# A change to a kernel

A Trainium2 kernel in raw Bass. Each change is traced through the code before it is run; then its result is given, and at the end why.

## The inputs

From the reference program:

~~~python
D_MODEL = 1024
BATCH = 1
SEQ = 256
DEPTH = 2
DEC_BATCH = 8
DEC_SEQ = 4
PAST_LEN = 1024
PAGE_SIZE = 128
N_EVEN = (DEPTH + 1) // 2
N_ODD = DEPTH // 2
A_WIDTH = D_MODEL // 2
A_GROUPS = 8
CHUNK = 128
B_WIDTH = D_MODEL // 2
CONV_W = 31
C_HEADS = 16
KV_GROUPS = 4
HEAD_DIM = D_MODEL // C_HEADS
HPG = C_HEADS // KV_GROUPS
CMP_BLOCK = 32
CMP_STRIDE = 16
CMP_HID = 2 * HEAD_DIM
SEL_BLOCK = 64
N_SEL = 16
WINDOW = 512
WIN_Q_BLOCK = 128
SEL_Q_BLOCK = 32
N_BUCKETS = 32
MAX_DIST = 128
SCALE = HEAD_DIM ** -0.5
D_FF = ((8 * D_MODEL // 3 + 127) // 128) * 128
EPS = 1e-6
NEG = -1e30
FORCE = 1e6
kernel_name = 'hybrid_gmlp_conformer_nsa_step'
~~~

The reference program's inputs, by name, type and shape:

~~~text
x_prompt: float32 [1, 256, 1024]
x_sample: float32 [8, 4, 1024]
c_prompt: float32 [1, 1024]
c_sample: float32 [8, 1024]
cache_cmp_kv: float32 [80, 128, 1, 2, 4, 64]
cache_sel_kv: float32 [80, 128, 1, 2, 4, 64]
page_table: int32 [8, 8]
state_win_kv: float32 [1, 8, 512, 2, 4, 64]
state_conv: float32 [1, 8, 30, 512]
ada_w: float32 [2, 1024, 9216]
ada_b: float32 [2, 9216]
norm_g: float32 [2, 3, 1024]
ffn_w1: float32 [2, 2, 1024, 5632]
ffn_w2: float32 [2, 2, 2816, 1024]
even_w_in: float32 [1, 1024, 2048]
even_w_out: float32 [1, 1024, 1024]
gmlp_v_g: float32 [1, 512]
gmlp_ws: float32 [1, 8, 128, 128]
gmlp_bs: float32 [1, 8, 128]
conv_w: float32 [1, 31, 512]
conv_b: float32 [1, 512]
conv_ln_g: float32 [1, 512]
conv_ln_b: float32 [1, 512]
nsa_w_in: float32 [1, 1024, 2608]
nsa_w_out: float32 [1, 1024, 1024]
q_norm_g: float32 [1, 64]
k_norm_g: float32 [1, 64]
cmp_pe: float32 [1, 2, 32, 64]
cmp_w1: float32 [1, 2, 2048, 128]
cmp_w2: float32 [1, 2, 128, 64]
rel_bias: float32 [32, 16]
~~~

## The kernel

This version passes the check below. Parts that the changes do not touch are left out, as marked.

~~~python
import math
from contextlib import ExitStack
import numpy as np
import concourse.bass as bass
import concourse.mybir as mybir
F32 = mybir.dt.float32
F32R = mybir.dt.float32r
I32 = mybir.dt.int32
ALU = mybir.AluOpType
ACT = mybir.ActivationFunctionType
AX = mybir.AxisListType
P = 128
D = 1024
KD = D // P
NP_, NB, NT = 256, 8, 4
NS = NB * NT
# ... lines 17 to 20 left out
AW = 512
# ... lines 22 to 25 left out
UW = 256
# ... lines 27 to 31 left out
NCMP_S, NCMP_P = 63, 15
# ... lines 33 to 42 left out
ADA_UNITS = 3 * D // UW
# ... lines 44 to 49 left out
C_ID, C_BD, C_UP, C_BLK, C_GRP, C_HALF = 0, 128, 256, 384, 416, 544
C_OH, C_NEW, C_WIN, C_J = 546, 546 + 224, 546 + 224 + 128, 546 + 224 + 132
C_ANTI = C_J + 14
C_COLS = C_ANTI + P
# ... lines 54 to 90 left out
def emit(nc, a, out):
    with ExitStack() as ctx:
        at = [nc.sbuf_base + (-nc.sbuf_base) % 64]
        def sb(name, shape, dt=F32, where=None):
            size = int(np.prod(shape[1:])) * 4
            spot = where if where is not None else at
            h = nc.alloc_sbuf_tensor_at(name, shape, dt, offset=spot[0])
            spot[0] += size + (-size) % 64
            assert spot[0] <= nc.sbuf_usable_end, (name, spot[0])
            return h
        def sem(name):
            return ctx.enter_context(nc.semaphore(name))
        ps = ctx.enter_context(nc.psum_tensor("ps", [P, 8, 512], F32))
        const = sb("const", [P, C_COLS])
# ... lines 105 to 128 left out
        spot = [base]
# ... lines 130 to 133 left out
        spot = [base]
        xin = sb("xin", [P, 3, D], where=spot)
        rows = sb("rows", [P, 5, P], where=spot)
        spot = [base + (KF + 2) * T * 8 + 256]
        wT = sb("wT", [P, 8, P], where=spot)
        wS = sb("wS", [NS, 8, NS], where=spot)
        bsT = sb("bsT", [P, 4, P], where=spot)
        cS = sb("cS", [P, 4, NB, 34], where=spot)
        wsn = sb("wsn", [P, 8, P], where=spot)
        stn = sb("stn", [120, 2, AW], where=spot)
        vns = sb("vns", [NS, AW], where=spot)
        cst = sb("cst", [NS, 2, AW], where=spot)
        spot = [base]
# ... lines 147 to 154 left out
        spot = [base]
# ... lines 156 to 160 left out
        biasc = sb("biasc", [P, 64], where=spot)
        bnew = sb("bnew", [P, 4, NS], where=spot)
        gN = sb("gN", [P, 2, 48], where=spot)
# ... lines 164 to 170 stand in the diff
        assert spot[0] <= base + LATE_AT, spot[0] - base
        spot = [base + LATE_AT]
        gw = sb("gw", [P, KD, 48], where=spot)
# ... lines 174 to 193 left out
        kss = sb("kss", [NCMP_S, 12], where=d_spot)
        e_spot = [reuse]
        KS = [sb(f"KS{i}", [P, 528], where=e_spot) for i in range(2)]
# ... lines 197 to 203 stand in the diff
        kr = [sb(f"kr{i}", [P, 12, 256], where=f_spot) for i in range(2)]
        vr = [sb(f"vr{i}", [P, 12, 256], where=f_spot) for i in range(2)]
        assert f_spot[0] <= nc.sbuf_usable_end
        spot = [ada_at]
        w1c = sb("w1c", [P, 2, 16, P], where=spot)
        spot = [ada_at]
        S = sb("S", [P, 1664], where=spot)
        PTs = sb("PTs", [P, 15, P], where=spot)
        spot = [h_at]
        craw = [sb(f"craw{i}", [P, 4, 2, 256], where=spot) for i in range(2)]
        kcn = sb("kcn", [NCMP_S, 4, 2, HD], where=spot)
        assert spot[0] <= h_at + 8 * KD * T
        spot = [h_at]
        Ur = sb("Ur", [P, 16, 256], where=spot)
        spot = [h_at]
# ... lines 219 to 222 left out
        spot = [tmp_at]
        vcn = sb("vcn", [NCMP_S, NB, 4, HD], where=spot)
        hid = sb("hid", [P, 4, NCMP_S], where=spot)
        mix_landed = sem("mix_landed")
        const_landed, setup_landed = sem("const_landed"), sem("setup_landed")
        credits = sem("credits")
        ones_ready = sem("ones_ready")
        rows_turned = sem("rows_turned")
        vecs_ready = sem("vecs_ready")
        cT_ready = sem("cT_ready")
        x_turned = sem("x_turned")
        x_ready = sem("x_ready")
        raw_landed = [sem(f"raw_landed{s}") for s in range(2)]
        hi_done, lo_done, unit_used = sem("hi_done"), sem("lo_done"), sem("unit_used")
# ... lines 237 to 240 left out
        var_ready, std_ready = sem("var_ready"), sem("std_ready")
# ... lines 242 to 244 left out
        ws_turned, ws_ready, st_turned = sem("ws_turned"), sem("ws_ready"), sem("st_turned")
# ... lines 246 to 265 left out
        group_ready, scored, negmax, exped, scaled, p_turned, pt_ready, pc_ready, o_summed, o_taken = (
            sem(n) for n in ("group_ready", "scored", "negmax", "exped", "scaled", "p_turned", "pt_ready",
# ... lines 268 to 282 left out
        MIX_LANDED = 16 * (4 + NT * NB)
        ident = const[:, C_ID:C_ID + P]
# ... lines 285 to 291 left out
        uses, count = [0, 0], {}
        order = [0] + [x for f in range(4) for x in (ADA_IN_W1[f], ADA_IN_W2[f]) if x is not None]
        previous = [None, None]
        before = {}
        n = 0
        for third in order:
            for u in range(ADA_UNITS):
# ... lines 299 to 301 left out
                count[third, u] = 16 * uses[s]
                before[third, u] = previous[s]
                previous[s] = n
# ... lines 305 to 310 stand in the diff
            eng.sem_inc(passed[name], 1)
        block = ctx.enter_context(nc.Block())
        @block.sync
        def _(sp):
            sp.dma_start(const[:, :], a["consts"]).then_inc(const_landed, 16)
            def send(n, parity, src, k, at_=0):
# ... lines 317 to 326 left out
            def ffn(f):
                base = FFN_BASE[f]
                t1, t2 = ADA_IN_W1[f], ADA_IN_W2[f]
                with sp.Fori(0, HALF_PAIRS) as j:
                    send(base + 2 * j, 0, w1v[f][:, :, bass.ds(j * UW, UW)], KD)
# ... lines 332 to 356 left out
            def odd():
# ... lines 358 to 364 left out
                sp.wait_ge(ada_used, 6 * ADA_UNITS)
# ... lines 366 to 401 left out
        def _(pool):
# ... lines 403 to 491 left out
            pool.memset(ones[:, :], 1.0).then_inc(ones_ready, 1)
            pool.memset(cT[:, :, :], 0.0).then_inc(ones_ready, 1)
            pool.memset(rows[:, :, :], 0.0).then_inc(ones_ready, 1)
            pool.wait_ge(ones_ready, 3)
# ... lines 496 to 502 left out
            pool.dma_start(rows[0:KD, 4, :], a["c_prompt"].rearrange("b (c p) -> (b c) p", p=P)).then_inc(setup_landed, 16)
            pool.dma_start(rows[KD:KD * NC, 4, :], a["c_sample"].rearrange("b (c p) -> (b c) p", p=P)).then_inc(setup_landed, 16)
            pool.dma_start(xin[:, 0:2, :], a["x_prompt"][0].rearrange("(t p) d -> p t d", p=P)).then_inc(setup_landed, 16)
            pool.dma_start(xin[0:NS, 2, :], a["x_sample"].rearrange("b t d -> (b t) d")).then_inc(setup_landed, 16)
            pool.dma_start(wsn[:, :, :], a["gmlp_ws"][0].rearrange("g t s -> t g s")).then_inc(mix_landed, 16)
            for h in range(2):
                src = a["gmlp_bs"][0, h:8:2, :].rearrange("(i g) t -> i g t", i=1).to_broadcast([64, 4, P])
                pool.dma_start(bsT[64 * h:64 * h + 64, :, :], src).then_inc(mix_landed, 16)
            pool.dma_start(stn[:, :, :], a["state_conv"][0].rearrange("(h b) w c -> (b w) h c", h=2)).then_inc(mix_landed, 16)
            pool.dma_start(ptab[:, :], a["page_table"].rearrange("(i b) j -> i (b j)", i=1)).then_inc(table_landed, 16)
            pool.memset(wS[:, :, :], 0.0).then_inc(ones_ready, 1)
            pool.wait_ge(ones_ready, 4)
            with nc.allow_non_contiguous_dma(reason="eight 4 x 4 blocks for each group"):
                for b in range(NB):
                    for t in range(NT):
                        pool.dma_start(wS[NT * b:NT * b + NT, :, NT * b + t],
                                       a["gmlp_ws"][0, :, t, 0:NT].rearrange("g s -> s g")).then_inc(mix_landed, 16)
# ... lines 520 to 539 left out
        def _(act):
            def split(n, parity):
                act.wait_ge(raw_landed[parity], (n - parity) * 8 + 16)
                act.wait_ge(unit_used, n + 1)
                nc.scalar.activation(wH[parity][:, :], raw[parity][:, :], ACT.Copy).then_inc(hi_done, 1)
            def take_ada(third, n):
                act.wait_ge(ada_used, n + 1)
                act.wait_ge(ada_turned, n + 1)
                nc.scalar.activation(mpart[:, :], ps[:, 6, 0:UW], ACT.Copy).then_inc(mpart_ready, 1)
            def ffn(f):
                base = FFN_BASE[f]
                t1, t2 = ADA_IN_W1[f], ADA_IN_W2[f]
                with act.Fori(0, HALF_PAIRS) as j:
# ... lines 553 to 561 left out
                    nc.scalar.activation(hidH[:, bass.ds(2 * j, 2), :], th[:, :, :], ACT.Copy).then_inc(hidhi_done, 1)
# ... lines 563 to 583 left out
            def norm(k):
                act.wait_ge(var_ready, STAT_OF[k] + 1)
                nc.scalar.activation(rowt[:, 1, :], rowt[:, 0, :], ACT.Sqrt).then_inc(std_ready, 1)
                for h in range(2):
                    act.wait_ge(y_ready, 2 * k + h + 1)
                    nc.scalar.activation(hH[:, 4 * h:4 * h + 4, :], tmp[:, 4 * h:4 * h + 4, :], ACT.Copy).then_inc(hhi_done, 1)
            def even():
# ... lines 591 to 603 left out
                act.wait_ge(var_ready, STAT_V + 1)
# ... lines 605 to 608 left out
                for t in range(2):
                    act.wait_ge(v_turned, t + 1)
                    nc.scalar.activation(vn[:, t, :], ps[:, 4 + t, :], ACT.Copy).then_inc(vn_ready, 1)
                act.wait_ge(v_turned, 3)
                nc.scalar.activation(vns[:, :], ps[0:NS, 6, :], ACT.Copy).then_inc(vn_ready, 1)
                act.wait_ge(mix_ready, 1)
                nc.scalar.activation(hH[:, 0:4, :], tmp[:, 0:4, :], ACT.Copy).then_inc(mixhi_done, 1)
                act.wait_ge(glu_turned, 1)
                nc.scalar.activation(cst[0:30, 0, :], ps[0:30, 4, :], ACT.Copy).then_inc(cst_ready, 1)
                nc.scalar.activation(cst[:, 1, :], ps[0:NS, 5, :], ACT.Copy).then_inc(cst_ready, 1)
                act.wait_ge(centred, 1)
                nc.scalar.activation(tmp[:, 4:8, :], acc[:, :, :], ACT.Square).then_inc(csq_done, 1)
                act.wait_ge(var_ready, STAT_LN + 1)
# ... lines 622 to 627 left out
                nc.scalar.activation(hH[:, 4:8, :], tmp[:, 4:8, :], ACT.Copy).then_inc(mixhi_done, 1)
# ... lines 629 to 635 left out
            def odd():
                act.wait_ge(gates_summed, 1)
                nc.scalar.activation(gT[:, :], ps[0:48, 6, 0:T], ACT.Sigmoid).then_inc(gate_ready, 1)
                with act.Fori(0, 5) as i:
                    for u in range(2):
                        act.wait_ge(unit_used, IN1 + 2 * i + u + 3)
                        split(IN1 + 2 * i + u + 2, u)
                        nc.scalar.activation(zT[:, bass.ds(4 * i + 2 * u, 2), :], ps[:, 2 * u:2 * u + 2, 0:T], ACT.Copy).then_inc(z_done, 1)
                for t in range(3):
                    act.wait_ge(kv_turned, t + 1)
                    b = 3 * (t % 2)
                    if t < 2:
                        nc.scalar.activation(kvn[:, t, :], ps[:, b:b + 3, :].rearrange("p b n -> p (b n)"), ACT.Copy).then_inc(kv_rows, 1)
                    else:
                        nc.scalar.activation(kvs[:, :], ps[0:NS, b:b + 3, :].rearrange("p b n -> p (b n)"), ACT.Copy).then_inc(kv_rows, 1)
# ... lines 651 to 661 left out
                nc.scalar.activation(peT[:, :], ps[:, 5, 0:32], ACT.Copy).then_inc(pe_copied, 1)
                act.wait_ge(peb_summed, 1)
                nc.scalar.activation(peb[:, :], ps[:, 5, 32:34], ACT.Copy).then_inc(peb_ready, 1)
                act.wait_ge(bias_summed, 1)
                nc.scalar.activation(bias[:, 0:896], ps[:, 6, 160:161].to_broadcast([P, 896]), ACT.Copy).then_inc(bias_ready, 1)
                nc.scalar.activation(bias[:, 896:1056], ps[:, 6, 0:160], ACT.Copy).then_inc(bias_ready, 1)
                nc.scalar.activation(biasc[:, 0:NCMP_S], ps[:, 6, 161:224], ACT.Copy).then_inc(bias_ready, 1)
                def take_pairs(b, v, done):
                    for n in (0, 2):
                        act.wait_ge(cre_turned, 8 * b + 4 * v + n + 5)
                        act.wait_ge(chid_summed, done)
                        nc.scalar.activation(XTs[v][:, :, P * n:P * n + P], ps[:, n, :].rearrange("p (g q) -> p g q", g=4),
                                             ACT.Copy).then_inc(xta_ready, 1)
# ... lines 675 to 683 left out
                def compressed(s, v, n, V, turned, K, ahead=None):
# ... lines 685 to 692 left out
                    if v == 1:
                        nc.scalar.activation(V, rows_, ACT.Copy).then_inc(ckv_taken, 1)
                    else:
# ... lines 696 to 699 left out
                        nc.scalar.activation(K, ps[:, 6, 0:512 if n == NCMP_P else 256].rearrange("p (g n) -> p g n", n=128)[:, :, 0:n],
                                             ACT.Copy).then_inc(kc_ready, 1)
# ... lines 702 to 705 left out
                with act.Fori(0, NB - 1) as b:
                    step(b, 0, False)
                    step(b, 1, False)
# ... lines 709 to 719 stand in the diff
                                                   accum_out=smallP[:, sl, 1, br:br + 1])
                    ins.then_inc(exped, 1)
                def turned_out(r, G):
# ... lines 723 to 734 stand in the diff
                    nc.scalar.activation(S[:, 1600:1663], S[:, 1600:1663], ACT.Exp, bias=smallS[:, 0:1],
                                         accum_out=smallS[:, 1:2]).then_inc(s_cexp, 1)
                    for b2 in range(2):
# ... lines 738 to 743 left out
                        for k in range(6):
                            act.wait_ge(kt_turned, 12 * i + 6 * b2 + k + 13)
                            nc.scalar.activation(KT[:, k // 3, 512 * (k % 3):512 * (k % 3) + 512], ps[:, 4 + k % 2, :], ACT.Copy).then_inc(kt_ready, 1)
# ... lines 747 to 749 left out
                    for k in range(4):
                        act.wait_ge(s_pturned, 4 * i + k + 1)
                        rows_, n = (P, 4) if k < 3 else (64, 3)
                        if k < 3:
                            nc.scalar.activation(PTs[:, 4 * k:4 * k + 4, :], ps[:, 4 + k % 2, :].rearrange("p (n q) -> p n q", n=4), ACT.Copy).then_inc(s_pready, 1)
                        else:
                            nc.scalar.activation(PTs[0:NS, 12:14, :], ps[0:NS, 5, 0:256].rearrange("p (n q) -> p n q", n=2), ACT.Copy).then_inc(s_pready, 1)
                            nc.scalar.activation(PTs[0:NCMP_S, 14, :], ps[0:NCMP_S, 5, 256:384], ACT.Copy).then_inc(s_pready, 1)
                act.wait_ge(s_done, 4)
                for h in range(2):
                    nc.scalar.activation(hH[:, 4 * h:4 * h + 4, :], zT[:, 4 * h:4 * h + 4, :], ACT.Copy).then_inc(ohi_done, 1)
                out_stage(OUT1, 4)
            def results():
                for t in range(3):
# ... lines 764 to 766 left out
                    nc.scalar.activation(xin[0:n, t, :], ps[0:n, b:b + 2, :].rearrange("p b n -> p (b n)"), ACT.Copy).then_inc(y_rows, 1)
            act.sem_inc(exped, 2)
            act.sem_inc(pt_ready, 2)
# ... lines 770 to 773 left out
            act.wait_ge(ones_ready, 3)
            nc.scalar.activation(cT[:, :, 0:NC], ps[:, 4, 0:KD * NC].rearrange("p (i k) -> p k i", k=KD), ACT.Silu).then_inc(cT_ready, 1)
            for c in range(KD):
                act.wait_ge(x_turned, c + 1)
                nc.scalar.activation(xT[:, c, :], ps[:, c % 4, 0:T], ACT.Copy).then_inc(x_ready, 1)
            act.wait_ge(x_ready, KD)
# ... lines 780 to 799 left out
        def _(dve):
            seen = [0]
            def link(ins):
# ... lines 803 to 815 left out
            def lower(n, parity):
                dve.wait_ge(hi_done, n + 1)
                nc.vector.tensor_tensor(wL[parity][:, :], raw[parity][:, :], wH[parity][:, :].bitcast(F32),
                                        ALU.subtract).then_inc(lo_done, 1)
            def finish_ada(third, u, n, ln):
                dve.wait_ge(ada_turned, n + 2)
                ln(nc.vector.tensor_reduce(msum[:, :, :],
                                           ps[:, 7, 0:256].rearrange("p (c j i) -> p c i j", c=2, j=4)[:, :, 0:NC, :],
                                           AX.X, ALU.add))
                bias = vecA[:, bass.ds(third * 24 + 2 * u, 2)].rearrange("p (c i) -> p c i", i=1).to_broadcast([P, 2, NC])
                dst = adaT[:, third, bass.ds(2 * u, 2), :]
                nc.vector.tensor_tensor(dst, msum[:, :, :], bias, ALU.add).then_inc(ada_done, 1)
            def pair_update(third, q, banks, n_last, ln):
                dve.wait_ge(unit_used, n_last + 3)
                g = adaT[:, third, :, :]
                for t in range(2):
                    x = xT[:, bass.ds(2 * q + t, 1), :]
                    ins = nc.vector.scalar_tensor_tensor(out=x[:, 0, 0:NP_], in0=ps[:, banks + t, 0:NP_],
# ... lines 834 to 840 left out
            def norm(k, ffn_gate):
                l, part = divmod(k, 3)
                A = adaT[:, k, :, :]
                dve.wait_ge(ms_ready, STAT_OF[k] + 1)
                nc.vector.tensor_scalar(rowt[:, 0, :], ps[:, 7, 0:T], 1.0 / D, EPS, ALU.mult, ALU.add).then_inc(var_ready, 1)
                dve.wait_ge(ada_done, ADA_UNITS * (k + 1) + 1)
                g = vecB[:, (3 * l + part) * 8:(3 * l + part) * 8 + 8].rearrange("p (c i) -> p c i", i=1).to_broadcast([P, KD, NC])
                nc.vector.scalar_tensor_tensor(out=gs[:, :, :], in0=A[:, 8:16, :], scalar=1.0, in1=g, op0=ALU.add, op1=ALU.mult)
                if ffn_gate:
                    nc.vector.tensor_scalar(A[:, 16:24, :], A[:, 16:24, :], 0.5, None, ALU.mult)
                dve.wait_ge(std_ready, STAT_OF[k] + 1)
                link(nc.vector.reciprocal(rowt[:, 2, :], rowt[:, 1, :]))
                for h in range(2):
                    c0, c1 = 4 * h, 4 * h + 4
                    y = tmp[:, c0:c1, :]
                    r = rowt[:, 2:3, :].to_broadcast([P, 4, T])
                    link(nc.vector.tensor_tensor(y, xT[:, c0:c1, :], r, ALU.mult))
                    for c in range(c0, c1):
                        nc.vector.tensor_scalar(tmp[:, c, 0:NP_], tmp[:, c, 0:NP_], gs[:, c, 0:1], A[:, c, 0:1],
                                                ALU.mult, ALU.add)
                    ys = y[:, :, NP_:T].rearrange("p c (b t) -> p c b t", t=NT)
                    wide = lambda v: v.rearrange("p c (b t) -> p c b t", t=1).to_broadcast([P, 4, NB, NT])
                    link(nc.vector.tensor_tensor(ys, ys, wide(gs[:, c0:c1, 1:NC]), ALU.mult))
                    nc.vector.tensor_tensor(ys, ys, wide(A[:, c0:c1, 1:NC]), ALU.add).then_inc(y_ready, 1)
                for h in range(2):
                    dve.wait_ge(hhi_done, 2 * k + h + 1)
                    nc.vector.tensor_tensor(hL[:, 4 * h:4 * h + 4, :], tmp[:, 4 * h:4 * h + 4, :],
                                            hH[:, 4 * h:4 * h + 4, :].bitcast(F32), ALU.subtract).then_inc(h_ready, 1)
# ... lines 869 to 911 left out
            def root(r, scale):
                dve.wait_ge(ms_ready, r + 1)
                nc.vector.tensor_scalar(rowt[:, 0, :], ps[:, 7, 0:T], scale, EPS, ALU.mult, ALU.add).then_inc(var_ready, 1)
                dve.wait_ge(std_ready, r + 1)
                link(nc.vector.reciprocal(rowt[:, 2, :], rowt[:, 1, :]))
            def even():
# ... lines 918 to 935 left out
                dve.wait_ge(vecs_ready, 4)
# ... lines 937 to 969 left out
                nc.vector.tensor_tensor(acc[:, :, :], acc[:, :, :], rowt[:, 2:3, :].to_broadcast([P, 4, T]), ALU.subtract).then_inc(centred, 1)
                root(STAT_LN, 1.0 / AW)
                nc.vector.tensor_tensor(acc[:, :, :], acc[:, :, :], rowt[:, 2:3, :].to_broadcast([P, 4, T]), ALU.mult).then_inc(ln_ready, 1)
# ... lines 973 to 982 left out
            def odd():
# ... lines 984 to 991 left out
                for pair in range(4):
                    tok = gcon[:, G_TOK + NS * pair:G_TOK + NS * pair + NS].rearrange("p (i t) -> p i t", i=1).to_broadcast([P, 3, NS])
                    ins = nc.vector.tensor_tensor(gm[:, pair, :, :], ps[:, 6, 128:224].rearrange("p (b t) -> p b t", b=3), tok, ALU.mult)
                link(ins)
                nc.vector.tensor_reduce(gR[:, :, :], gm[:, :, :, :], AX.X, ALU.add).then_inc(gates_ready, 1)
                for m in range(3):
# ... lines 998 to 1005 left out
                    else:
                        for h in range(2):
                            z = zT[:, 12 + 4 * h:14 + 4 * h, :]
                            ins = nc.vector.tensor_tensor(z, z, tmp[:, 4 + 2 * h:6 + 2 * h, :], ALU.mult)
# ... lines 1010 to 1021 left out
                def key_norm(turned, s, n, copies, ln):
# ... lines 1023 to 1028 left out
                    for i in range(copies):
                        dst = kcn[0:n, :, i, :] if copies == 2 else kcn[0:n, 0:2, :, :].rearrange("p a b d -> p (a b) d")
                        ins = nc.vector.tensor_tensor(dst, ps[0:n, 5, 0:256].rearrange("p (g d) -> p g d", g=4), r, ALU.mult)
# ... lines 1032 to 1045 left out
                key_norm(0, 0, NCMP_P, 2, link)
# ... lines 1047 to 1049 left out
                    step(b, 0, False, ln)
                    step(b, 1, False, ln)
                    ln.end()
# ... lines 1053 to 1067 stand in the diff
                    ln(nc.vector.tensor_scalar(f, smallP[:, sl, 1, :], 1e-30, None, ALU.max))
                    ln(nc.vector.reciprocal(f, f))
                    gate = gN[:, t, :].rearrange("p (b h) -> p b h", b=3)[:, :, bass.ds(8 * G + 2 * (r // 4) + r % 2, 1)].rearrange("p b i -> p (b i)")
                    ln(nc.vector.tensor_tensor(f, f, gate, ALU.mult))
                    for br, (c0, c1) in enumerate(((0, ncmp), (16, 16 + nk), (272, 272 + nk))):
                        ins = nc.vector.tensor_scalar(Pp[sl][:, c0:c1], Pp[sl][:, c0:c1], f[:, br:br + 1], None, ALU.mult)
                    ins.then_inc(scaled, 1)
                def turned_out(r, G):
                    t, sl = r // 2 % 2, r % 2
# ... lines 1077 to 1083 stand in the diff
                    dve.wait_ge(o_summed, 16 * G + r + 3)
                    nc.vector.tensor_copy(zT[half, bass.ds(4 * G + 2 * gp + chunk, 1), P * t:P * t + P],
                                          ps[half, 7, 0:P].rearrange("p (i q) -> p i q", i=1)).then_inc(o_taken, 1)
                dve.wait_ge(gates_ready, 1)
# ... lines 1088 to 1096 stand in the diff
                            take(r - 1, G)
                    take(15, G)
                    ln.end()
                col = lambda c, n=1: smallS[:, c:c + n]
                with dve.Fori(0, 4) as i:
# ... lines 1102 to 1107 left out
                    ln(nc.vector.tensor_reduce(col(9), sc, AX.X, ALU.max))
# ... lines 1109 to 1115 left out
                    ln(nc.vector.tensor_reduce(E, quad[:, :, 1:4], AX.X, ALU.add))
# ... lines 1117 to 1172 left out
            dve.sem_inc(pc_ready, 2)
# ... lines 1174 to 1181 left out
            dve.sem_inc(ada_done, 1)
            dve.wait_ge(rows_turned, 5)
            nc.vector.tensor_copy(vecA[:, 0:P], ps[:, 5, 0:P]).then_inc(vecs_ready, 1)
# ... lines 1185 to 1201 stand in the diff
            lower(0, 0)
            lower(1, 1)
# ... lines 1204 to 1209 stand in the diff
            norm(3, True)
            ffn(2)
            norm(4, False)
            odd()
            norm(5, True)
            ffn(3)
        @block.tensor
        def _(pe):
# ... lines 1218 to 1230 left out
            def ada_unit(third, u, n, landed):
                pe.wait_ge(ada_landed[ada_slot[third, u]], landed)
                pe.wait_ge(mpart_ready, n + 1)
                for i in range(2):
                    for j in range(4):
                        k = 2 * j + i
                        mm = nc.tensor.matmul(ps[32 * j:32 * j + 32, 6, 0:UW], cT[:, k, :], ada[ada_slot[third, u]][:, k, :],
                                              start=(i == 0), stop=(i == 1), skip_group_check=True)
                mm.then_inc(ada_used, 1)
            def turn_ada(n):
                pe.wait_ge(mpart_ready, n + 2)
                pe.wait_ge(ada_done, n + 1)
                for c in range(2):
                    mm = nc.tensor.transpose(ps[:, 7, c * P:c * P + P], mpart[:, c * P:c * P + P], ident)
                mm.then_inc(ada_turned, 1)
            def sum_squares(k):
                pe.wait_ge(sq_done, 4 * (k + 1))
                pe.wait_ge(ada_done, 1 + ADA_UNITS * ADA_BEFORE_NORM[k])
                for c in range(KD):
                    mm = nc.tensor.matmul(ps[:, 7, 0:T], ones[:, :], tmp[:, c, :], start=(c == 0), stop=(c == KD - 1))
                mm.then_inc(ms_ready, 1)
            def ffn(f):
# ... lines 1253 to 1267 left out
                def pair(q, banks):
                    n = base + KF + 4 * q
                    pe.wait_ge(xupd_done, 4 * PAIR_STAGE[f] + q + 1)
                    for u in range(4):
                        pe.wait_ge(hid_done, HALF_PAIRS * (f + 1) + (1 if u == 3 else 0))
                        unit(n + u, u % 2, banks, W2CUT[u], W2CUT[u + 1], hidH, hidL, u == 0, u == 3)
                        if t2 is not None:
                            if u > 0:
                                turn_ada(first_ada[t2] + 3 * q + u - 1)
                            if u < 3:
                                per = 32 if u != 1 else 16
                                ada_unit(t2, u, first_ada[t2] + 3 * q + u, count[t2, u] + per * q)
                if t1 is not None:
                    turn_ada(first_ada[t1] + ADA_UNITS - 1)
# ... lines 1282 to 1284 left out
            def even():
                def project(i):
                    for u in range(2):
                        pe.wait_ge(zin_done, 2 * i + u + 1)
                        unit(IN0 + 2 * i + u, u, 2 * u, 0, KD, hH, hL, True, True)
                pe.wait_ge(h_ready, 4)
# ... lines 1291 to 1296 stand in the diff
                with pe.Fori(2, 4) as i:
                    project(i)
                pe.wait_ge(v_ready, 4)
                for t in range(2):
                    for c in range(4):
                        mm = nc.tensor.transpose(ps[:, 4 + t, c * P:c * P + P], vT[:, c, t * P:t * P + P], ident)
                    mm.then_inc(v_turned, 1)
                for c in range(4):
                    mm = nc.tensor.transpose(ps[0:NS, 6, c * P:c * P + P], vT[:, c, NP_:T], ident)
                mm.then_inc(v_turned, 1)
                pe.wait_ge(vn_ready, 3)
                pe.wait_ge(ws_ready, 7)
                pe.wait_ge(glu_ready, 4)
                for c in range(4):
                    for h in range(2):
                        o, ch = ps[64 * h:64 * h + 64, c, :], slice(c * P + 64 * h, c * P + 64 * h + 64)
                        for t in range(2):
                            nc.tensor.matmul(o[:, t * P:t * P + P], vn[:, t, ch], wT[:, 2 * c + h, :], start=True, stop=True)
                        mm = nc.tensor.matmul(o[:, NP_:T], vns[:, ch], wS[:, 2 * c + h, :], start=True, stop=True)
# ... lines 1316 to 1335 left out
            def odd():
                pe.wait_ge(late_landed, 16 * LATE)
                pe.wait_ge(h_ready, 10)
                pe.wait_ge(ada_done, 6 * ADA_UNITS + 1)
# ... lines 1340 to 1371 left out
                nc.tensor.matmul(ps[:, 6, 0:224], TE[:, :], const[:, C_OH:C_OH + 224], start=True, stop=True).then_inc(bias_summed, 1)
                nc.tensor.transpose(ps[:, 5, 0:32], perow[:, :], const[0:32, C_ID:C_ID + 32]).then_inc(pe_turned, 1)
# ... lines 1374 to 1393 left out
                def compress(s, v, n, pairs, turned, keys, copies, ahead=None):
# ... lines 1395 to 1407 left out
                    if v == 0:
# ... lines 1409 to 1414 left out
                        for g in range(4 if copies == 2 else 2):
                            mm = nc.tensor.transpose(ps[:, 6, P * g:P * g + n], flat[:, P * g:P * g + P], const[0:n, C_ID:C_ID + n])
# ... lines 1417 to 1428 left out
                def scores(r, G):
                    gp, chunk, t, sl = r // 8, r // 4 % 2, r // 2 % 2, r % 2
                    nk, ncmp, off = (P, 7, P) if t == 0 else (2 * P, NCMP_P, 0)
# ... lines 1432 to 1440 stand in the diff
                    nc.tensor.matmul(A[:, 0:16 + nk], q, KS[gp][half, 0:16 + nk], start=True, stop=False, skip_group_check=True)
                    nc.tensor.matmul(A[:, 16:16 + nk], anti, rel[:, off:off + nk], start=False, stop=False, skip_group_check=True)
                    c0 = off + 31
                    nc.tensor.matmul(A[:, 0:ncmp], anti, rel[:, c0:c0 + 16 * ncmp - 15:16], start=False, stop=True, skip_group_check=True)
                    nc.tensor.matmul(B[:, 16:16 + nk], q, KS[gp][half, 272:272 + nk], start=True, stop=False, skip_group_check=True)
                    nc.tensor.matmul(B[:, 16:16 + nk], anti, rel[:, off:off + nk], start=False, stop=True, skip_group_check=True).then_inc(scored, 1)
                def turn(r, G):
# ... lines 1448 to 1458 stand in the diff
                    pe.wait_ge(pt_ready, 16 * G + r + 3)
                    pe.wait_ge(pc_ready, 16 * G + r + 3)
                    pe.wait_ge(o_taken, 16 * G + r + 11)
                    o = ps[64 * sl:64 * sl + 64, 7, 0:P]
                    nc.tensor.matmul(o, VC[gp][0:ncmp, :], PC[sl][0:ncmp, :], start=True, stop=False, skip_group_check=True)
                    for br in range(2):
                        for k in range(tiles):
                            c = P * (tiles * br + k)
                            mm = nc.tensor.matmul(o, VS[gp][:, k, br, :], PT[sl][:, c:c + P], start=False,
                                                  stop=(br == 1 and k == tiles - 1), skip_group_check=True)
                    mm.then_inc(o_summed, 1)
# ... lines 1470 to 1478 stand in the diff
                    weigh(15, G)
                with pe.Fori(0, 4) as i:
# ... lines 1481 to 1487 left out
                    nc.tensor.matmul(ps[:, 7, 0:14], const[:, C_GRP:C_GRP + P], smallS[:, 112:126], start=True, stop=True).then_inc(imp_summed, 1)
                    for b2 in range(2):
                        pe.wait_ge(s_kn, 2 * i + b2 + 1)
                        for k in range(6):
                            pe.wait_ge(kt_ready, 12 * i + 6 * b2 + k + 1)
                            G = k // 3
                            for n in range(4):
                                mm = nc.tensor.transpose(ps[:, 4 + k % 2, P * n:P * n + P], kr[b2][:, 4 * (k % 3) + n, P * G:P * G + P], ident)
# ... lines 1496 to 1533 left out
                    nc.tensor.transpose(ps[:, 7, P:2 * P], S[:, 0:P], ident).then_inc(s_oturned, 1)
                pe.wait_ge(o_split, 2)
                out_stage(OUT1, 4)
            pe.sem_inc(p_turned, 2)
# ... lines 1538 to 1544 left out
            pe.wait_ge(const_landed, 16)
            pe.wait_ge(setup_landed, SETUP_LANDED)
            R = lambda n, k: rows[0:n, k, :]
            nc.tensor.transpose(ps[:, 4, 0:KD * NC], rows[0:KD * NC, 4, :], const[0:KD * NC, C_ID:C_ID + KD * NC]).then_inc(rows_turned, 1)
            for k, n, col in ((0, P, 0), (1, 16, P), (2, 64, 256), (3, 4 * CW, 384)):
                nc.tensor.transpose(ps[:, 5, col:col + n], rows[0:n, k, :], const[0:n, C_ID:C_ID + n]).then_inc(rows_turned, 1)
            for c in range(KD):
                if c >= 4:
                    pe.wait_ge(x_ready, c - 3)
# ... lines 1554 to 1571 stand in the diff
                ada_unit(0, u, u, count[0, u])
                turn_ada(u)
# ... lines 1574 to 1579 stand in the diff
            sum_squares(3)
            ffn(2)
            sum_squares(4)
            odd()
            sum_squares(5)
            ffn(3)
            pe.wait_ge(xupd_done, 26)
            for t in range(3):
# ... lines 1588 to 1590 left out
                for c in range(KD):
                    mm = nc.tensor.transpose(ps[0:n, 2 * (t % 2) + c // 4, c % 4 * P:c % 4 * P + P], xT[:, c, cols], ident)
                mm.then_inc(y_turned, 1)
NORM_OF = [0, 2, 3, 5]
STAT_OF = [0, 1, 4, 5, 6, 7]
# ... lines 1596 to 1614 left out
~~~

## The check

Each version is built for the chip and then run in the instruction-level simulator with its race detector on. The run must end, and the outputs must be finite and agree with the reference within bounds. A version can fail by a data race, a semaphore race, a deadlock, NaN or inf, wrong values, a read of memory that it has not written, or a refusal by the build. The simulator fills memory that was never written with NaN and refuses most reads of bytes that still belong to an earlier tile.

## Change 1, to the kernel above

~~~diff
--- before.py
+++ after.py
@@ -164,7 +164,7 @@
         gR = sb("gR", [P, 4, 3], where=spot)
         KCp = sb("KCp", [P, 4, 16], where=spot)
         vcp = sb("vcp", [NCMP_P, 4, HD], where=spot)
-        smallP = sb("smallP", [P, 2, 3, 3], where=spot)
+        smallP = sb("smallP", [P, 3, 3, 3], where=spot)
         smallS = sb("smallS", [P, 160], where=spot)
         x_spot = [spot[0]]
         kvn = sb("kvn", [P, 2, 12 * P], where=spot)
@@ -197,7 +197,7 @@
         qS = [sb(f"qS{i}", [P, 2, NP_], where=e_spot) for i in range(2)]
         VS = [sb(f"VS{i}", [P, 2, 2, HD], where=e_spot) for i in range(2)]
         VC = [sb(f"VC{i}", [NCMP_P, HD], where=e_spot) for i in range(2)]
-        Pp = [sb(f"Pp{i}", [P, 528], where=e_spot) for i in range(2)]
+        Pp = [sb(f"Pp{i}", [P, 528], where=e_spot) for i in range(3)]
         PT = [sb(f"PT{i}", [P, 512], where=e_spot) for i in range(2)]
         PC = [sb(f"PC{i}", [NCMP_P, P], where=e_spot) for i in range(2)]
         f_spot = [x_spot[0]]
@@ -305,6 +305,9 @@
                 n += 1
         first_ada = {third: ADA_UNITS * k for k, third in enumerate(order)}
         assert [order[k] for k in range(6)] == list(range(6))
+        SCORE_BANKS = (0, 2, 5)
+        def earlier(r):
+            return r if r >= 3 else (2, 1, 1)[r]
         passed = {name: sem(f"passed_{name}") for name in ("sp", "pool", "pe")}
         def hold(eng, name, semaphore, value):
             eng.wait_ge(semaphore, value)
@@ -709,11 +712,11 @@
                 step(NB - 1, 0, True)
                 step(NB - 1, 1, True)
                 def exps(r, G):
-                    t, sl = r // 2 % 2, r % 2
+                    t, sl = r // 2 % 2, r % 3
                     nk, ncmp = (P, 7) if t == 0 else (2 * P, NCMP_P)
                     act.wait_ge(negmax, 16 * G + r + 1)
-                    act.wait_ge(p_turned, 16 * G + r + 1)
-                    b = 2 * sl
+                    act.wait_ge(p_turned, 16 * G + earlier(r))
+                    b = SCORE_BANKS[sl]
                     for br, (dst, src) in enumerate(((Pp[sl][:, 0:ncmp], ps[:, b, 0:ncmp]), (Pp[sl][:, 16:16 + nk], ps[:, b, 16:16 + nk]),
                                                      (Pp[sl][:, 272:272 + nk], ps[:, b + 1, 16:16 + nk]))):
                         ins = nc.scalar.activation(dst, src, ACT.Exp, bias=smallP[:, sl, 0, br:br + 1],
@@ -723,12 +726,13 @@
                     sl, n = r % 2, 256 if r // 2 % 2 == 0 else 512
                     act.wait_ge(p_turned, 16 * G + r + 3)
                     act.wait_ge(o_summed, 16 * G + r + 1)
-                    nc.scalar.activation(PT[sl][:, 0:n], ps[:, 4 + sl, 0:n], ACT.Copy).then_inc(pt_ready, 1)
+                    nc.scalar.activation(PT[sl][:, 0:n], ps[:, 4, 0:n], ACT.Copy).then_inc(pt_ready, 1)
                 with act.Fori(0, 2) as G:
                     exps(0, G)
+                    exps(1, G)
                     for r in range(16):
-                        if r < 15:
-                            exps(r + 1, G)
+                        if r < 14:
+                            exps(r + 2, G)
                         turned_out(r, G)
                 with act.Fori(0, 4) as i:
                     act.wait_ge(s_cmax, i + 1)
@@ -1053,15 +1057,15 @@
                 step(NB - 1, 0, True, link)
                 step(NB - 1, 1, True, link)
                 def maxima(r, G, ln):
-                    t, sl = r // 2 % 2, r % 2
+                    t, sl = r // 2 % 2, r % 3
                     nk, ncmp = (P, 7) if t == 0 else (2 * P, NCMP_P)
                     dve.wait_ge(scored, 16 * G + r + 1)
                     mx = smallP[:, sl, 2, :]
-                    nc.vector.tensor_reduce(mx[:, 0:1], ps[:, 2 * sl, 0:ncmp], AX.X, ALU.max)
-                    ln(nc.vector.tensor_reduce(mx[:, 1:3], ps[:, 2 * sl:2 * sl + 2, 16:16 + nk], AX.X, ALU.max))
+                    nc.vector.tensor_reduce(mx[:, 0:1], ps[:, SCORE_BANKS[sl], 0:ncmp], AX.X, ALU.max)
+                    ln(nc.vector.tensor_reduce(mx[:, 1:3], ps[:, SCORE_BANKS[sl]:SCORE_BANKS[sl] + 2, 16:16 + nk], AX.X, ALU.max))
                     nc.vector.tensor_scalar(smallP[:, sl, 0, :], mx, -1e20, -1.0, ALU.max, ALU.mult).then_inc(negmax, 1)
                 def scale(r, G, ln):
-                    t, sl = r // 2 % 2, r % 2
+                    t, sl = r // 2 % 2, r % 3
                     nk, ncmp = (P, 7) if t == 0 else (2 * P, NCMP_P)
                     dve.wait_ge(exped, 16 * G + r + 3)
                     f = smallP[:, sl, 2, :]
@@ -1077,7 +1081,7 @@
                     ncmp = 7 if t == 0 else NCMP_P
                     dve.wait_ge(p_turned, 16 * G + r + 3)
                     dve.wait_ge(o_summed, 16 * G + r + 1)
-                    nc.vector.tensor_copy(PC[sl][0:ncmp, :], ps[0:ncmp, 2 * sl + 1, 384:512]).then_inc(pc_ready, 1)
+                    nc.vector.tensor_copy(PC[sl][0:ncmp, :], ps[0:ncmp, SCORE_BANKS[r % 3] + 1, 384:512]).then_inc(pc_ready, 1)
                 def take(r, G):
                     gp, chunk, t = r // 8, r // 4 % 2, r // 2 % 2
                     half = slice(64 * (r % 2), 64 * (r % 2) + 64)
@@ -1088,9 +1092,10 @@
                 with dve.Fori(0, 2) as G:
                     ln = Links(G, 16 * 4, 2)
                     maxima(0, G, ln)
+                    maxima(1, G, ln)
                     for r in range(16):
-                        if r < 15:
-                            maxima(r + 1, G, ln)
+                        if r < 14:
+                            maxima(r + 2, G, ln)
                         scale(r, G, ln)
                         turned_out(r, G)
                         if r > 0:
@@ -1185,17 +1190,6 @@
             nc.vector.tensor_copy(vecA[:, P:144], ps[:, 5, P:P + 16]).then_inc(vecs_ready, 1)
             nc.vector.tensor_copy(vecB[:, :], ps[:, 5, 256:256 + 64]).then_inc(vecs_ready, 1)
             nc.vector.tensor_copy(vecC[:, :], ps[:, 5, 384:384 + 4 * CW]).then_inc(vecs_ready, 1)
-            dve.wait_ge(mix_landed, MIX_LANDED)
-            dve.wait_ge(const_landed, 16)
-            for h in range(2):
-                dve.wait_ge(ws_turned, h + 1)
-                up = const[:, C_UP:C_UP + P].rearrange("p (i t) -> p i t", i=1).to_broadcast([P, 4, P])
-                nc.vector.tensor_tensor(wT[:, 4 * h:4 * h + 4, :], ps[:, h, :].rearrange("p (g t) -> p g t", g=4), up, ALU.mult).then_inc(ws_ready, 1)
-            blk = const[0:NS, C_BLK:C_BLK + NS].rearrange("p (i t) -> p i t", i=1).to_broadcast([NS, 8, NS])
-            nc.vector.tensor_tensor(wS[:, :, :], wS[:, :, :], blk, ALU.mult).then_inc(ws_ready, 1)
-            for c in range(4):
-                dve.wait_ge(st_turned, c + 1)
-                nc.vector.tensor_copy(cS[:, c, :, 0:30], ps[:, 2 + c % 2, 0:240].rearrange("p (b w) -> p b w", w=30)).then_inc(ws_ready, 1)
             dve.wait_ge(vecs_ready, 4)
             for u in range(ADA_UNITS):
                 finish_ada(0, u, u, link)
@@ -1204,6 +1198,17 @@
             norm(0, True)
             ffn(0)
             norm(1, False)
+            dve.wait_ge(mix_landed, MIX_LANDED)
+            dve.wait_ge(const_landed, 16)
+            for h in range(2):
+                dve.wait_ge(ws_turned, h + 1)
+                up = const[:, C_UP:C_UP + P].rearrange("p (i t) -> p i t", i=1).to_broadcast([P, 4, P])
+                nc.vector.tensor_tensor(wT[:, 4 * h:4 * h + 4, :], ps[:, 4 + h, :].rearrange("p (g t) -> p g t", g=4), up, ALU.mult).then_inc(ws_ready, 1)
+            blk = const[0:NS, C_BLK:C_BLK + NS].rearrange("p (i t) -> p i t", i=1).to_broadcast([NS, 8, NS])
+            nc.vector.tensor_tensor(wS[:, :, :], wS[:, :, :], blk, ALU.mult).then_inc(ws_ready, 1)
+            dve.wait_ge(st_turned, 1)
+            for c in range(4):
+                nc.vector.tensor_copy(cS[:, c, :, 0:30], ps[:, 6 + c // 2, 256 * (c % 2):256 * (c % 2) + 240].rearrange("p (b w) -> p b w", w=30)).then_inc(ws_ready, 1)
             even()
             norm(2, True)
             ffn(1)
@@ -1291,6 +1296,7 @@
                 with pe.Fori(0, 2) as i:
                     project(i)
                 pe.wait_ge(vsq_done, 1)
+                pe.wait_ge(ws_ready, 7)
                 for c in range(4):
                     mm = nc.tensor.matmul(ps[:, 7, 0:T], ones[:, :], tmp[:, c, :], start=(c == 0), stop=(c == 3))
                 mm.then_inc(ms_ready, 1)
@@ -1432,9 +1438,9 @@
                     half = slice(64 * sl, 64 * sl + 64)
                     if r % 8 == 0:
                         pe.wait_ge(group_ready, 16 * G + 8 * gp + 8)
-                    pe.wait_ge(exped, 16 * G + r + 1)
-                    pe.wait_ge(pc_ready, 16 * G + r + 1)
-                    A, B = ps[:, 2 * sl, :], ps[:, 2 * sl + 1, :]
+                    pe.wait_ge(exped, 16 * G + earlier(r))
+                    pe.wait_ge(pc_ready, 16 * G + earlier(r))
+                    A, B = ps[:, SCORE_BANKS[r % 3], :], ps[:, SCORE_BANKS[r % 3] + 1, :]
                     q = qS[gp][half, chunk, P * t:P * t + P]
                     anti = const[:, C_ANTI:C_ANTI + P]
                     rel = Ur[:, bass.ds(8 * G + 2 * (r // 4) + r % 2, 1), :].rearrange("p i n -> p (i n)")
@@ -1448,11 +1454,10 @@
                     t, sl = r // 2 % 2, r % 2
                     ncmp = 7 if t == 0 else NCMP_P
                     pe.wait_ge(scaled, 16 * G + r + 1)
-                    pe.wait_ge(pt_ready, 16 * G + r + 1)
-                    pe.wait_ge(pc_ready, 16 * G + r + 1)
+                    pe.wait_ge(pt_ready, 16 * G + r + 2)
                     for k, c in enumerate((16, 272) if t == 0 else (16, 144, 272, 400)):
-                        nc.tensor.transpose(ps[:, 4 + sl, P * k:P * k + P], Pp[sl][:, c:c + P], ident)
-                    nc.tensor.transpose(ps[0:ncmp, 2 * sl + 1, 384:512], Pp[sl][:, 0:ncmp], ident).then_inc(p_turned, 1)
+                        nc.tensor.transpose(ps[:, 4, P * k:P * k + P], Pp[r % 3][:, c:c + P], ident)
+                    nc.tensor.transpose(ps[0:ncmp, SCORE_BANKS[r % 3] + 1, 384:512], Pp[r % 3][:, 0:ncmp], ident).then_inc(p_turned, 1)
                 def weigh(r, G):
                     gp, t, sl = r // 8, r // 2 % 2, r % 2
                     ncmp, tiles = (7, 1) if t == 0 else (NCMP_P, 2)
@@ -1470,9 +1475,10 @@
                 pe.wait_ge(u_landed, 16)
                 with pe.Fori(0, 2) as G:
                     scores(0, G)
+                    scores(1, G)
                     for r in range(16):
-                        if r < 15:
-                            scores(r + 1, G)
+                        if r < 14:
+                            scores(r + 2, G)
                         turn(r, G)
                         if r > 0:
                             weigh(r - 1, G)
@@ -1554,18 +1560,6 @@
                 for t in range(2):
                     nc.tensor.transpose(ps[:, c % 4, t * P:t * P + P], xin[:, t, c * P:c * P + P], ident)
                 nc.tensor.transpose(ps[:, c % 4, NP_:T], xin[0:NS, 2, c * P:c * P + P], const[0:NS, C_ID:C_ID + NS]).then_inc(x_turned, 1)
-            pe.wait_ge(mix_landed, MIX_LANDED)
-            pe.wait_ge(x_ready, KD)
-            for g in range(8):
-                mm = nc.tensor.transpose(ps[:, g // 4, g % 4 * P:g % 4 * P + P], wsn[:, g, :], ident)
-                if g % 4 == 3:
-                    mm.then_inc(ws_turned, 1)
-            for c in range(4):
-                if c >= 2:
-                    pe.wait_ge(ws_ready, c + 2)
-                for h in range(2):
-                    mm = nc.tensor.transpose(ps[:, 2 + c % 2, 120 * h:120 * h + 120], stn[:, h, c * P:c * P + P], const[0:120, C_ID:C_ID + 120])
-                mm.then_inc(st_turned, 1)
             pe.wait_ge(ones_ready, 3)
             pe.wait_ge(cT_ready, 1)
             for u in range(ADA_UNITS):
@@ -1574,6 +1568,18 @@
             sum_squares(0)
             ffn(0)
             sum_squares(1)
+            pe.wait_ge(mix_landed, MIX_LANDED)
+            for g in range(8):
+                mm = nc.tensor.transpose(ps[:, 4 + g // 4, g % 4 * P:g % 4 * P + P], wsn[:, g, :], ident)
+                if g % 4 == 3:
+                    mm.then_inc(ws_turned, 1)
+            for c in range(4):
+                if c == 2:
+                    pe.wait_ge(var_ready, STAT_OF[1] + 1)
+                for h in range(2):
+                    at_ = 256 * (c % 2) + 120 * h
+                    mm = nc.tensor.transpose(ps[:, 6 + c // 2, at_:at_ + 120], stn[:, h, c * P:c * P + P], const[0:120, C_ID:C_ID + 120])
+            mm.then_inc(st_turned, 1)
             even()
             sum_squares(2)
             ffn(1)
~~~

### Trace

1. Hunks in order:
- smallP [P,2,3,3] to [P,3,3,3].
- Pp from two buffers to three, in `e_spot`.
- `SCORE_BANKS = (0, 2, 5)` and `earlier(r)`.
- ACT `exps`: slot r % 3, p_turned threshold, banks 0/1, 2/3, 5/6. `turned_out` reads bank 4 only, and `exps` runs two ahead.
- DVE `maxima`, `scale`, `turned_out`: slots and banks, with `maxima` two ahead.
- DVE block for wT, wS and cS moves from setup to after `norm(1, False)`. wT reads banks 4/5, cS reads banks 6/7, and st_turned is waited at 1.
- PE `even`: extra `pe.wait_ge(ws_ready, 7)`.
- PE `scores`, `turn` and loop: new thresholds, bank 4, pc_ready wait dropped from `turn`.
- PE wsn/stn transposes move to after `sum_squares(1)`, and the `x_ready, KD` wait goes with the old block.

2. Space. smallP goes from 72 to 108 bytes; both pad to 128, so nothing after it moves. Pp adds 528*4 = 2112 bytes to `e_spot`, already 64-aligned. The end of that region and its neighbours are in left-out lines, so the total cannot be formed. PT and PC shift by 2112 under the same names.

3. exped, pt_ready, pc_ready and p_turned each start at 2, from `act.sem_inc(exped, 2)`, `act.sem_inc(pt_ready, 2)`, `dve.sem_inc(pc_ready, 2)` and `pe.sem_inc(p_turned, 2)`. Stage r of group G therefore leaves each at 16G+r+3. For r >= 3, `earlier(r)` = r, and 16G+r is exactly stage r-3, the former user of the slot. At G=1, r=0 waits 18 = stage 15 (15%3=0). r=1 waits 17 = stage 14, stronger than the needed 13. r=2 waits 17 = stage 14 (14%3=2). At G=0 the initial 2 satisfies 2, 1, 1. The thresholds fit.

4. Can the two-ahead order lock? PE runs scores(0), scores(1), then scores(r+2), turn(r), weigh(r-1).
- r=0: scores(2) needs only the initial counts, and turn(0) needs scaled 1 and pt_ready 2. DVE runs maxima 0, 1, 2, then scale(0) after exped 3. ACT has issued exps(0) and exps(1) before exps(2).
- r=5: scores(7) needs exped and pc_ready 16G+7, stage 4. DVE `turned_out(4)` needs turn(4), issued one trip earlier, and o_summed 16G+5. The printed take pairs weigh(r) with 16G+r+3, so that is weigh(2), already issued.
- turn(5) waits `pt_ready, 16 * G + r + 2` = 16G+7, the ACT copy of stage 4. It lies after exps(6), whose scores(6) PE issued at r=4.
- r=14 and 15 issue no scores; weigh(15) follows the loop.

No cycle appears.

5. PSUM within the loop. Bank 4 is now single, and turn(r) waits for ACT's copy of stage r-1, so write and read do not meet. Is the dropped pc_ready wait missed? turn(r) writes columns 384:512 of the score bank. The old reader there is DVE stage r-3, and scores(r) waited for it, earlier on the same engine. Its own readers finished before scaled: exps(r) via exped, maxima before negmax. Slot 2 uses 5 and 6, `o` uses 7, PT uses 4, so no bank is doubly assigned. The first matmul of A and of B has start=True; the PSUM page of the Trainium skill says this clears the whole bank's bits in the written quadrants, and no other accumulation is open there.

6. smallP. Row 0 of slot r%3 is rewritten by maxima(r), which waits scored(r), which waited for exped of r-3, the bias reader. Row 1 is rewritten by exps(r) after p_turned of r-3, which follows scaled of r-3. Row 2 is DVE-only. Pp is rewritten after the same p_turned count, and every column transposed was written by that stage: t=0 uses 0:7, 16:144 and 272:400; t=1 runs to 528. Links still sees one link from maxima and three from scale in each of 16 stages, 64 per group, matching `16 * 4`.

7. First use of banks 5 and 6 by scores(2, 0). Formerly bank 5 was first touched by turn(1), behind scaled, hence behind DVE's and ACT's compression work. Now the waits are `exped >= 1` and `pc_ready >= 1`, met by the initial 2. What orders the last compression reads, such as ACT's `nc.scalar.activation(V, rows_, ACT.Copy)`, or the bank 5 reads of key_norm and the bank 6 K copy? Only `group_ready >= 8` from scores(0), `u_landed >= 16`, and any waits at the end of compress. The bank behind `rows_`, group_ready's producer and those waits are left out. The question stays open; the printed lines show neither a race nor its absence.

8. The moved PE block, bank by bank. Banks 4 and 5: `sum_squares(1)` waits `sq_done, 8`, which follows the updated xT, so the ffn(0) readers are finished. Bank 6: the last ada_unit of a pair is followed at u=3 by turn_ada, which waits mpart_ready n+2, ACT's copy out of bank 6. Bank 7: c=0,1 go to bank 6; c=2 waits `var_ready, STAT_OF[1] + 1` = 2, incremented by the very tensor_scalar that reads bank 7 in norm(1). Closed by that line.

9. The moved DVE block. wT half h reads bank 4+h after ws_turned h+1. cS reads columns 0:240 and 256:496 of banks 6 and 7 after the single st_turned increment on the last transpose, which the TensorE page says completes in program order. Widths match the PE's `at_`, at most 496 of 512. Each instruction has at most one PSUM input.

10. Who next overwrites banks 4 to 7? `project` uses banks 0 to 3. The bank 7 sum is behind the new `ws_ready, 7`, and the v transposes into 4, 5, 6 come later on PE. DVE reaches 7 before even(), needing only PE's transposes and the landed DMAs, so this wait cannot lock.

11. Do wsn and stn survive ffn(0)? They share a spot with wT, wS and cS, placed at base + (KF+2)*T*8 + 256, past room for two KF*T fp32 buffers and more. wT and cS had to live through ffn(0) in the passing code, with cS before wsn and stn in the sequence and vns after them. No printed write hits them. PE waits `mix_landed, MIX_LANDED` before reading, and DVE waits it before wS.

12. The removed `x_ready, KD`: ada_unit and turn_ada use only banks 6 and 7, and ffn(0) follows sum_squares(0). The sq_done it waits comes from squares of xT, after ACT's own `act.wait_ge(x_ready, KD)`. Banks 0 to 3 are therefore still ordered. `vecs_ready, 4` remains ahead of finish_ada.

13. Weighing: all printed counts, banks and orders close. The riskiest new access is scores(2, 0) writing banks 5 and 6 early, which only group_ready, u_landed or an unseen compression wait can order; a data race there is the leading alternative, followed by an unseen overlap from Pp's 2112 bytes. Among visible accesses the riskiest is the stn transpose into bank 7, closed by the var_ready wait. The forecast is a pass, with moderate confidence.

Verdict before the run: it passes the check (chance of passing: 62 in 100).

### Result

The version passed the check.

## Why change 1 passed

A near version failed with a data race:

~~~text
PsumBankConflict: PSUM bank conflict (core 0): PE WRITE(ps) and the earlier DVE READ(ps) both use PSUM bank 2, partitions 0-31, and nothing orders them: the earlier instruction is DVE instruction #56 and engine PE is only synchronized with DVE instructions through #55.
Prior Instruction I-3234 : DVE TensorCopy wait:S[st_turned]>=3 out=[dt.float32@cS_83_set+544:[[1088, 128], [34, 8], [1, 30]]] in=[dt.float32@ps_set+1024:[[4096, 128], [1, 240]]]  update:S[ws_ready]++1
[cut]
~~~

From that version to this one:

~~~diff
--- before.py
+++ after.py
@@ -1197,4 +1197,6 @@
             lower(1, 1)
             norm(0, True)
+            ffn(0)
+            norm(1, False)
             dve.wait_ge(mix_landed, MIX_LANDED)
             dve.wait_ge(const_landed, 16)
@@ -1202,12 +1204,10 @@
                 dve.wait_ge(ws_turned, h + 1)
                 up = const[:, C_UP:C_UP + P].rearrange("p (i t) -> p i t", i=1).to_broadcast([P, 4, P])
-                nc.vector.tensor_tensor(wT[:, 4 * h:4 * h + 4, :], ps[:, h, :].rearrange("p (g t) -> p g t", g=4), up, ALU.mult).then_inc(ws_ready, 1)
+                nc.vector.tensor_tensor(wT[:, 4 * h:4 * h + 4, :], ps[:, 4 + h, :].rearrange("p (g t) -> p g t", g=4), up, ALU.mult).then_inc(ws_ready, 1)
             blk = const[0:NS, C_BLK:C_BLK + NS].rearrange("p (i t) -> p i t", i=1).to_broadcast([NS, 8, NS])
             nc.vector.tensor_tensor(wS[:, :, :], wS[:, :, :], blk, ALU.mult).then_inc(ws_ready, 1)
+            dve.wait_ge(st_turned, 1)
             for c in range(4):
-                dve.wait_ge(st_turned, c + 1)
-                nc.vector.tensor_copy(cS[:, c, :, 0:30], ps[:, 2 + c % 2, 0:240].rearrange("p (b w) -> p b w", w=30)).then_inc(ws_ready, 1)
-            ffn(0)
-            norm(1, False)
+                nc.vector.tensor_copy(cS[:, c, :, 0:30], ps[:, 6 + c // 2, 256 * (c % 2):256 * (c % 2) + 240].rearrange("p (b w) -> p b w", w=30)).then_inc(ws_ready, 1)
             even()
             norm(2, True)
@@ -1297,4 +1297,5 @@
                     project(i)
                 pe.wait_ge(vsq_done, 1)
+                pe.wait_ge(ws_ready, 7)
                 for c in range(4):
                     mm = nc.tensor.matmul(ps[:, 7, 0:T], ones[:, :], tmp[:, c, :], start=(c == 0), stop=(c == 3))
@@ -1566,18 +1567,18 @@
                 turn_ada(u)
             sum_squares(0)
+            ffn(0)
+            sum_squares(1)
             pe.wait_ge(mix_landed, MIX_LANDED)
-            pe.wait_ge(x_ready, KD)
             for g in range(8):
-                mm = nc.tensor.transpose(ps[:, g // 4, g % 4 * P:g % 4 * P + P], wsn[:, g, :], ident)
+                mm = nc.tensor.transpose(ps[:, 4 + g // 4, g % 4 * P:g % 4 * P + P], wsn[:, g, :], ident)
                 if g % 4 == 3:
                     mm.then_inc(ws_turned, 1)
             for c in range(4):
-                if c >= 2:
-                    pe.wait_ge(ws_ready, c + 2)
+                if c == 2:
+                    pe.wait_ge(var_ready, STAT_OF[1] + 1)
                 for h in range(2):
-                    mm = nc.tensor.transpose(ps[:, 2 + c % 2, 120 * h:120 * h + 120], stn[:, h, c * P:c * P + P], const[0:120, C_ID:C_ID + 120])
-                mm.then_inc(st_turned, 1)
-            ffn(0)
-            sum_squares(1)
+                    at_ = 256 * (c % 2) + 120 * h
+                    mm = nc.tensor.transpose(ps[:, 6 + c // 2, at_:at_ + 120], stn[:, h, c * P:c * P + P], const[0:120, C_ID:C_ID + 120])
+            mm.then_inc(st_turned, 1)
             even()
             sum_squares(2)
~~~

The riskiest place is the moved wsn/stn block: DVE reads PSUM results that PE later overwrites, so PE needs a wait covering the last read. Here the block uses banks 4 to 7. After it, `project` writes only banks 0 to 3, and `pe.wait_ge(ws_ready, 7)` precedes the bank 7 sum and the later v transposes into banks 4 to 6. Seven is 2 (wT) + 1 (wS) + 4 (cS), so every read is covered. Bank 7's earlier reader is covered by `pe.wait_ge(var_ready, STAT_OF[1] + 1)`.

The near version kept banks 0 to 3 and placed the block before `ffn(0)`. PE's last wait there was `ws_ready, c + 2` = 5 at c=3, which covers the c=1 copy. The message's DVE copy waits `st_turned>=3`, so it is c=2 reading bank 2 (#56), one past #55. The PE write is likely ffn(0)'s, whose lines are left out.

Before change 1 the block preceded the ada loop. `turn_ada(0)` waits for `ada_done` at 1, which `dve.sem_inc(ada_done, 1)` gives ahead of those copies, but from `turn_ada(1)` on PE waits for counts that `finish_ada` raises after them.

The deciding rule comes from the message: accesses by two engines to one PSUM bank and quadrant must be ordered. The PSUM page agrees.

On a chip. No chip run of this version is shown, and a pass in the simulator leaves that open.

The trace in hindsight. The forecast was right. Step 10 decided it: it names the new `ws_ready, 7` ahead of the bank 7 sum and the v transposes, with step 9's 2+1+4 = 7 and step 8's var_ready threshold of 2. The recounted thresholds (18, 17, 17 at G=1), the 64 links and the 2112 bytes agree with the code.

The pass settles step 7's doubt about banks 5 and 6 at scores(2, 0), for the simulator only, and step 2's unformed space total. Steps 8, 11 and 12 rest partly on left-out lines: ffn(0)'s readers and its ada units, the other users of that SBUF region, and who raises sq_done.

To carry over. When a block of PE transposes with DVE evacuations is moved past other PE work, recount whether PE's next write to each bank waits for the last evacuation, and whether the old place was protected by a later semaphore that the new place has already passed.
